# A change to a kernel

A Trainium2 kernel in Tile for eight cores. Each change is traced through the code before it is run; then its result is given, and at the end why.

## The inputs

From the reference program:

~~~python
D_MODEL = 1024
BATCH = 1
SEQ = 2048
DEPTH = 1
GRID_W = 64
CTX_LEN = 256
D_MIX = D_MODEL
RET_HEADS = 4
RET_DK = 128
RET_DV = 128
RET_W = RET_HEADS * RET_DV
RET_CHUNK = 128
ATT_HEADS = 8
ATT_KV_HEADS = 2
ATT_DH = 64
ATT_W = ATT_HEADS * ATT_DH
ATT_BLOCK = 128
WINDOW = 128
ROPE_BASE = 10000.0
EPS = 1e-6
NEG = -1e30
SPLIT_SIZES = (RET_HEADS * RET_DK, RET_HEADS * RET_DK, RET_W, RET_W,
               ATT_W, ATT_KV_HEADS * ATT_DH, ATT_KV_HEADS * ATT_DH, ATT_W)
IN_COLS = 4 * RET_W + 2 * ATT_W + 2 * ATT_KV_HEADS * ATT_DH
kernel_name = "hymba_retention_swa_sink_prefix_dit"
_drawn_inputs = setup_float32
def setup_float32(seed: int = 0) -> dict:
    key = jax.random.key(0)
    ks = jax.random.split(key, 12)
    f32 = jnp.float32
    x = jax.random.normal(ks[0], (BATCH, SEQ, D_MODEL), f32)
    c = jax.random.normal(ks[1], (BATCH, D_MODEL), f32)
    ctx = jax.random.normal(ks[2], (BATCH, CTX_LEN, D_MODEL), f32)
    c_ctx = jax.random.normal(ks[3], (D_MODEL,), f32)
    w_ada = jax.random.normal(ks[4], (DEPTH, D_MODEL, 3 * D_MODEL), f32) * (0.5 * D_MODEL ** -0.5)
    b_ada = jax.random.normal(ks[5], (DEPTH, 3 * D_MODEL), f32) * 0.02
    w_in = jax.random.normal(ks[6], (DEPTH, D_MODEL, IN_COLS), f32) * (D_MODEL ** -0.5)
    base_logit = jnp.log(2.0 ** (5.0 + jnp.arange(RET_HEADS, dtype=f32)) - 1.0)
    ret_decay_logit = base_logit[None, None, :] + 0.1 * jax.random.normal(ks[7], (DEPTH, 2, RET_HEADS), f32)
    ret_gn_w = 1.0 + 0.02 * jax.random.normal(ks[8], (DEPTH, RET_W), f32)
    att_sink = 0.5 * jax.random.normal(ks[9], (DEPTH, ATT_HEADS), f32)
    w_out = jax.random.normal(ks[10], (DEPTH, D_MIX, D_MODEL), f32) * (D_MIX ** -0.5)
    final_norm_w = 1.0 + 0.02 * jax.random.normal(ks[11], (D_MODEL,), f32)
    return {"x": x, "c": c, "ctx": ctx, "c_ctx": c_ctx, "w_ada": w_ada, "b_ada": b_ada,
            "w_in": w_in, "ret_decay_logit": ret_decay_logit, "ret_gn_w": ret_gn_w,
            "att_sink": att_sink, "w_out": w_out, "final_norm_w": final_norm_w}
def setup_float32(seed=0):
    import zlib
    import numpy as np
    out = dict(_drawn_inputs(seed))
    spreads = {}
    factors = {'ctx': 3.282, 'b_ada': 3.832, 'ret_gn_w': 8.0, 'att_sink': 8.0, 'final_norm_w': 2.826}
    for name, (base, spread) in spreads.items():
        noise = np.random.default_rng([zlib.crc32(name.encode()), seed]).standard_normal(out[name].shape)
        drawn = base * np.exp(spread * noise) if base else spread * noise
        out[name] = __import__('jax').numpy.asarray(drawn.astype(out[name].dtype))
    for name, factor in factors.items():
        out[name] = (out[name] * factor).astype(out[name].dtype)
    return out
def setup_inputs():
    return {k: jnp.asarray(v).astype(jnp.bfloat16) for k, v in setup_float32(0).items()}
~~~

## The kernel

This version passes the check below.

~~~python
import numpy as np
import ml_dtypes
import concourse.bass as bass
from concourse import mybir
F32 = mybir.dt.float32
BF = mybir.dt.bfloat16
AF = mybir.ActivationFunctionType
ALU = mybir.AluOpType
AX8 = ("core_a", "core_b", "hbm")
GROUPS = [list(range(8))]
EPS = 1e-6
NEG = -1e30
CQ, CK, CV, CG, CAQ, CAK, CAV, CAG = 0, 512, 1024, 1536, 2048, 2560, 2688, 2816
def input_shard_spec():
    return {
        "x": (None, AX8, None),
        "w_ada": (None, None, AX8),
        "b_ada": (None, AX8),
    }
def _rope_tables():
    pos = np.arange(2048)
    rows, cols = (pos // 64).astype(np.float64), (pos % 64).astype(np.float64)
    def ang(nf):
        inv = 10000.0 ** (-np.arange(nf) / nf)
        return np.concatenate([rows[:, None] * inv, cols[:, None] * inv], axis=-1)
    ar, aa = ang(32), ang(16)
    s = 64.0 ** -0.5
    parts = [
        np.cos(ar), np.sin(ar), -np.sin(ar),
        np.cos(aa) * s, np.sin(aa) * s, -np.sin(aa) * s,
        np.cos(aa), np.sin(aa), -np.sin(aa),
    ]
    t = np.concatenate(parts, axis=-1)
    t = t.reshape(8, 2, 128, t.shape[-1]).transpose(0, 2, 1, 3)
    return np.ascontiguousarray(t).astype(ml_dtypes.bfloat16)
def _mask_tables():
    m = np.zeros((8, 128, 2, 640), np.float32)
    u = np.zeros((8, 128, 2, 2, 128), np.float32)
    i = np.arange(128)[:, None]
    j = np.arange(128)[None, :]
    for c in range(8):
        for b in range(2):
            blk = 2 * c + b
            m[c, :, b, 256:384] = np.where((j >= i) & (blk > 0), 0.0, NEG)
            m[c, :, b, 512:640] = np.where((j <= i) & (blk < 15), 0.0, NEG)
            u[c, :, b, 0] = np.where((i >= j) & (blk > 0), 3e38, 0.0)
            u[c, :, b, 1] = np.where((i <= j) & (blk < 15), 3e38, 0.0)
    t = np.concatenate([m, u.reshape(8, 128, 2, 256)], axis=-1)
    return t.astype(ml_dtypes.bfloat16)
def _small_tables():
    p = np.arange(128, dtype=np.float32)
    t = np.zeros((8, 128, 18), np.float32)
    for c in range(8):
        for tt in range(2):
            for h in range(4):
                t[c, :, tt * 8 + h] = 255 - (128 * tt + p)
                t[c, :, tt * 8 + 4 + h] = 128 * tt + p
            t[c, :, 16 + tt] = (128 * tt + p) if c >= 4 else 255 - (128 * tt + p)
    return t
def kernel(tc, ins, outs):
    nc = tc.nc
    ET = mybir.EngineType
    from contextlib import ExitStack
    pid = nc.partition_id()
    with ExitStack() as st:
        st.enter_context(tc.manual_schedule(engines={ET.PE, ET.Activation, ET.DVE, ET.SP}))
        _body(tc, nc, pid, ins, outs, st)
def _body(tc, nc, pid, ins, outs, st):
    x, ctx = ins["x"], ins["ctx"]
    w_in = ins["w_in"][0].rearrange("(k p) n -> p k n", p=128)
    w_out = ins["w_out"][0].rearrange("(k p) n -> p k n", p=128)
    out = outs[0]
    rope_d = nc.inline_tensor(_rope_tables(), name="rope_tab")
    mask_d = nc.inline_tensor(_mask_tables(), name="mask_tab")
    small_d = nc.inline_tensor(_small_tables(), name="small_tab")
    ident_d = nc.inline_tensor(np.eye(128).astype(ml_dtypes.bfloat16), name="ident_tab")
    P1 = st.enter_context(tc.tile_pool(name="per", bufs=1))
    WK = st.enter_context(tc.tile_pool(name="work", bufs=2))
    PSM = st.enter_context(tc.tile_pool(name="psm", bufs=2, space=bass.MemoryType.PSUM))
    PSS = st.enter_context(tc.tile_pool(name="pss", bufs=2, space=bass.MemoryType.PSUM))
    PST = st.enter_context(tc.tile_pool(name="pst", bufs=2, space=bass.MemoryType.PSUM))
    def mm_tile(shape, dt=F32):
        return PSM.tile(shape, dt, name="mm", tag="mm")
    def tp_tile(shape, dt=BF):
        return PST.tile(shape, dt, name="tp", tag="tp")
    c2 = P1.tile([16, 128], BF, name="c2")
    wada = P1.tile([128, 8, 384], BF, name="wada", tag="w_ag")
    wada_d = ins["w_ada"][0].rearrange("(k p) n -> p k n", p=128)
    ident = P1.tile([128, 128], BF, name="ident")
    lgt = P1.tile([128, 8], BF, name="lgt")
    bada = P1.tile([2, 384], BF, name="bada")
    xt = P1.tile([128, 2, 1024], BF, name="xt")
    x_d = x[0].rearrange("(t p) d -> p t d", p=128)
    nc.sync.dma_start(out=c2[0:8, :], in_=ins["c"][0].rearrange("(k d) -> k d", d=128))
    nc.scalar.dma_start(out=c2[8:16, :], in_=ins["c_ctx"][:].rearrange("(k d) -> k d", d=128))
    nc.sync.dma_start(out=wada[:, 0:4, :], in_=wada_d[:, 0:4, :])
    nc.scalar.dma_start(out=ident[:], in_=ident_d[:])
    nc.sync.dma_start(out=xt[:, 0, :], in_=x_d[:, 0, :])
    nc.scalar.preload_act_table_set("natural_log_exp_and_others")
    nc.sync.dma_start(out=wada[:, 4:8, :], in_=wada_d[:, 4:8, :])
    nc.sync.dma_start(out=bada[:], in_=ins["b_ada"][0:1, :].broadcast_to([2, 384]))
    nc.sync.dma_start(out=xt[:, 1, :], in_=x_d[:, 1, :])
    nc.sync.dma_start(out=lgt[:], in_=ins["ret_decay_logit"][:].rearrange("a d h -> a (d h)").broadcast_to([128, 8]))
    W = {}
    def load_w(name, c0, n):
        w = P1.tile([128, 8, n], BF, name="w_" + name, tag="w_" + name)
        d = nc.sync.dma_start(out=w[:], in_=w_in[:, :, c0:c0 + n])
        W[name] = w
        return d
    load_w("akv", CAK, 256)
    wz = P1.tile([128, 512], BF, name="wz", tag="kvx")
    nc.vector.memset(wz[:], 0.0)
    lnsc = P1.tile([128, 1], F32, name="lnsc")
    nc.vector.memset(lnsc[:], float(-0.5 * np.log(128.0)))
    mhalf = P1.tile([128, 4], F32, name="mhalf")
    nc.vector.memset(mhalf[:], -0.5)
    eps_t = P1.tile([128, 1], F32, name="eps_t")
    nc.vector.memset(eps_t[:], EPS)
    ones2 = P1.tile([2, 128], BF, name="ones2")
    nc.vector.memset(ones2[:], 0.0)
    nc.vector.memset(ones2[0:1, :], 1.0)
    kTa = P1.tile([128, 2, 4, 128], BF, name="kTa")
    ckTa = P1.tile([128, 2, 256], BF, name="ckTa")
    for kk in (kTa[:].rearrange("p g b f -> p g (b f)"), ckTa[:]):
        nc.gpsimd.memset(kk[0:64, 1, :], 0.0)
        nc.gpsimd.memset(kk[0:1, 1, :], 1.0)
        nc.gpsimd.memset(kk[64:128, 0, :], 0.0)
        nc.gpsimd.memset(kk[64:65, 0, :], 1.0)
    va = P1.tile([128, 6, 2, 65], BF, name="va")
    nc.gpsimd.memset(va[:, :, :, 64:65], 1.0)
    qa = P1.tile([128, 2, 8, 128], BF, name="qa")
    nc.gpsimd.memset(qa[:], 0.0)
    dif = P1.tile([128, 384], F32, name="dif")
    nc.gpsimd.iota(dif[:], pattern=[[1, 384]], base=-128, channel_multiplier=-1, allow_small_or_imprecise_dtypes=True)
    iq = P1.tile([128, 2, 256], F32, name="iq")
    nc.gpsimd.iota(iq[:, 0, :], pattern=[[1, 256]], base=1, channel_multiplier=0, allow_small_or_imprecise_dtypes=True)
    nc.gpsimd.iota(iq[:, 1, :], pattern=[[-1, 256]], base=256, channel_multiplier=0, allow_small_or_imprecise_dtypes=True)
    wps = mm_tile([128, 512])
    for i in range(18):
        nc.tensor.matmul(wps[:], lhsT=wz[:, 0:128], rhs=wz[:], start=True, stop=True)
    cs = P1.tile([16, 128], BF, name="cs")
    ce = WK.tile([16, 128], F32, name="sl_e")
    nc.scalar.activation(ce[:], c2[:], AF.Exp, scale=-1.0)
    cl = WK.tile([16, 128], F32, name="sl_l")
    nc.scalar.activation(cl[:], ce[:], AF.Ln, bias=1.0)
    cg = WK.tile([16, 128], BF, name="sl_s")
    nc.scalar.activation(cg[:], cl[:], AF.Exp, scale=-1.0)
    nc.vector.tensor_mul(cs[:], c2[:], cg[:])
    csT_ps = mm_tile([128, 16], BF)
    nc.tensor.transpose(csT_ps[:], cs[:], ident[0:16, 0:16])
    csT = P1.tile([128, 2, 8], BF, name="csT")
    nc.vector.tensor_copy(csT[:].rearrange("p a k -> p (a k)"), csT_ps[:])
    ada_ps = mm_tile([2, 384])
    for k in range(8):
        nc.tensor.matmul(ada_ps[:], lhsT=csT[:, :, k], rhs=wada[:, k, :], start=(k == 0), stop=(k == 7))
    ada_my = P1.tile([2, 384], BF, name="ada_my")
    gate_ins = nc.vector.tensor_add(ada_my[:], ada_ps[:], bada[:])
    ada_all = P1.tile([2, 8, 384], BF, name="ada_all", tag="kvall")
    with tc.collective(replica_groups=GROUPS, shared_outs=[ada_all[:]], sems=1, stream="ada") as cc:
        (rs,) = cc.sems
        inc = cc.remote_dma_broadcast_einops(ada_all[:], ada_my[:], remote_sem=rs, repeat="R p f -> S p R f")
        cc.wait_inc(rs, inc, acquire=[ada_all[:]])
    adaf = ada_all[:].rearrange("p r f -> p (r f)")
    rope = P1.tile([128, 2, 384], BF, name="rope")
    d0 = nc.sync.dma_start(out=rope[:], in_=rope_d[bass.ds(pid, 1)].rearrange("a p t n -> p (a t) n"))
    tc.add_manual_dep(d0.ins, gate_ins.ins.name,
                      mybir.DependencyInfo(mybir.DependencyClass.Sync, mybir.DependencyReason.DATA), reason="ada first")
    wkv = P1.tile([128, 8, 1024], BF, name="wkv", tag="bigA")
    W["rk"], W["rv"] = wkv[:, :, 0:512], wkv[:, :, 512:1024]
    nc.sync.dma_start(out=W["rk"], in_=w_in[:, :, CK:CK + 512])
    small = P1.tile([128, 18], F32, name="small")
    nc.sync.dma_start(out=small[:], in_=small_d[bass.ds(pid, 1), :, :].rearrange("a p n -> p (a n)"))
    nc.sync.dma_start(out=W["rv"], in_=w_in[:, :, CV:CV + 512])
    ct = P1.tile([128, 2, 1024], BF, name="ct", tag="s_ct")
    ctx_d = ctx[0].rearrange("(t p) d -> p t d", p=128)
    nc.sync.dma_start(out=ct[:], in_=ctx_d)
    wqq = P1.tile([128, 8, 1024], BF, name="wqq", tag="bigB")
    W["aq"], W["rq"] = wqq[:, :, 0:512], wqq[:, :, 512:1024]
    nc.sync.dma_start(out=W["aq"], in_=w_in[:, :, CAQ:CAQ + 512])
    hsel = (pid % 4) * 128
    wc = P1.tile([128, 8, 256], BF, name="wc")
    nc.sync.dma_start(out=wc[:, :, 0:128], in_=w_in[:, :, bass.ds(hsel + CK, 128)])
    nc.sync.dma_start(out=wc[:, :, 128:256], in_=w_in[:, :, bass.ds(hsel + CV, 128)])
    nc.sync.dma_start(out=W["rq"], in_=w_in[:, :, CQ:CQ + 512])
    masks = P1.tile([128, 2, 896], BF, name="masks")
    nc.sync.dma_start(out=masks[:], in_=mask_d[bass.ds(pid, 1)].rearrange("a p t n -> p (a t) n"))
    sink = P1.tile([128, 8], BF, name="sink")
    nc.sync.dma_start(out=sink[:], in_=ins["att_sink"][:].broadcast_to([128, 8]))
    load_w("ag", CAG, 512)
    load_w("rg", CG, 512)
    gnw = P1.tile([128, 4], BF, name="gnw")
    nc.sync.dma_start(out=gnw[:], in_=ins["ret_gn_w"][0].rearrange("(k p) -> p k", p=128))
    wo = P1.tile([128, 8, 1024], BF, name="wo")
    nc.sync.dma_start(out=wo[:], in_=w_out)
    fnw = P1.tile([128, 1024], BF, name="fnw")
    nc.sync.dma_start(out=fnw[:], in_=ins["final_norm_w"][:].unsqueeze(0).broadcast_to([128, 1024]))
    def rstd_of(ms, n):
        r = WK.tile([128, n], F32, name="rs_r%d" % n, bufs=4)
        nc.gpsimd.tensor_scalar(out=r[:], in0=ms, scalar1=EPS, scalar2=None, op0=ALU.add)
        nc.gpsimd.tensor_tensor(out=r[:], in0=r[:], in1=mhalf[:, 0:n], op=ALU.pow)
        return r
    def normed(src, t, dve=False):
        sq = WK.tile([128, 1024], BF, name="sq", tag="xn", bufs=4)
        ss = WK.tile([128, 1], F32, name="ss", bufs=4)
        if dve:
            nc.vector.tensor_tensor_reduce(out=sq[:], in0=src[:, t, :], in1=src[:, t, :], scale=1.0, scalar=0.0,
                                           op0=ALU.mult, op1=ALU.add, accum_out=ss[:])
        else:
            nc.scalar.activation(sq[:], src[:, t, :], AF.Square, accum_out=ss[:])
        l = WK.tile([128, 1], F32, name="rs_l", bufs=4)
        nc.scalar.activation(l[:], ss[:], AF.Ln, bias=eps_t[:], scale=1.0 / 1024)
        r = WK.tile([128, 1], F32, name="rs_e", bufs=4)
        nc.scalar.activation(r[:], l[:], AF.Exp, scale=-0.5)
        xn = WK.tile([128, 1024], BF, name="xn", tag="xn", bufs=4)
        nc.vector.tensor_scalar(out=xn[:], in0=src[:, t, :], scalar1=r[:], scalar2=None, op0=ALU.mult)
        return xn
    def transp8(ps, xn):
        for k in range(8):
            nc.tensor.transpose(ps[:, k, :], xn[:, 128 * k:128 * k + 128], ident[:])
    hps = [PSS.tile([128, 8, 128], BF, name="ps_hT", tag="S") for t in range(2)]
    for t in range(2):
        xn = normed(xt, t, dve=(t == 1))
        transp8(hps[t], xn)
    adaT_ps = mm_tile([128, 16, 2], BF)
    for b in range(16):
        nc.tensor.transpose(adaT_ps[:, b, :], adaf[:, 128 * b:128 * b + 128], ident[0:2, 0:2])
    adaT = P1.tile([128, 16, 2], F32, name="adaT")
    nc.vector.tensor_scalar(out=adaT[:, 8:16, :], in0=adaT_ps[:, 8:16, :], scalar1=1.0, scalar2=None, op0=ALU.add)
    nc.vector.tensor_copy(adaT[:, 0:8, :], adaT_ps[:, 0:8, :])
    hT = P1.tile([128, 8, 256], BF, name="hT", tag="hT")
    hcT = P1.tile([128, 8, 256], BF, name="hcT", tag="s_hcT")
    KO = (0, 5, 1, 6, 2, 7, 3, 4)
    def modulate(ps, dst, t, j):
        for k in KO:
            o = dst[:, k, 128 * t:128 * t + 128]
            if k < 5:
                nc.vector.tensor_scalar(out=o, in0=ps[:, k, :], scalar1=adaT[:, 8 + k, j:j + 1],
                                        scalar2=adaT[:, k, j:j + 1], op0=ALU.mult, op1=ALU.add)
            else:
                nc.scalar.activation(o, ps[:, k, :], AF.Identity, scale=adaT[:, 8 + k, j:j + 1],
                                     bias=adaT[:, k, j:j + 1])
    for t in range(2):
        modulate(hps[t], hT, t, 0)
    def proj(name, t, n):
        ps = mm_tile([128, n])
        for k in KO:
            nc.tensor.matmul(ps[:], lhsT=hT[:, k, 128 * t:128 * t + 128], rhs=W[name][:, k, 0:n],
                             start=(k == KO[0]), stop=(k == KO[-1]))
        return ps
    def evac(ps, n):
        ev = WK.tile([128, n], BF, name="ev", tag="ev", bufs=5)
        nc.scalar.copy(ev[:], ps[:])
        return ev
    def rope_apply(dst, src, t, H, d, o):
        cos = rope[:, t, o:o + d].unsqueeze(1).unsqueeze(1).broadcast_to([128, H, 2, d])
        sn = rope[:, t, o + d:o + 3 * d].rearrange("p (s f) -> p s f", s=2).unsqueeze(1).broadcast_to([128, H, 2, d])
        a = WK.tile([128, H, 2, d], BF, name="ra", tag="ra")
        b = WK.tile([128, H, 2, d], BF, name="rb", tag="rb")
        nc.vector.tensor_mul(a[:], src, cos)
        nc.vector.tensor_mul(b[:], src, sn)
        nc.vector.tensor_add(dst[:, :, 0, :], a[:, :, 0, :], b[:, :, 1, :])
        nc.vector.tensor_add(dst[:, :, 1, :], a[:, :, 1, :], b[:, :, 0, :])
    kvx = P1.tile([128, 512], BF, name="kvx", tag="kvx")
    krs = []
    for t in range(2):
        ps = proj("akv", t, 256)
        ev = evac(ps, 256)
        kr = WK.tile([128, 2, 2, 32], BF, name="kr")
        rope_apply(kr[:], ev[:, 0:128].rearrange("p (h s f) -> p h s f", h=2, s=2), t, 2, 32, 288)
        nc.vector.tensor_copy(kvx[:, 256 + 128 * t:384 + 128 * t], ev[:, 128:256])
        krs.append(kr)
    rk = P1.tile([128, 2, 512], BF, name="rk")
    rv = P1.tile([128, 2, 512], BF, name="rv")
    rkT = P1.tile([128, 4, 256], BF, name="rkT")
    def rk_rope(t, ev):
        rope_apply(rk[:, t, :].rearrange("p (h s f) -> p h s f", h=4, s=2),
                   ev[:].rearrange("p (h s f) -> p h s f", h=4, s=2), t, 4, 64, 0)
    def rk_T(t):
        tp = tp_tile([128, 4, 128])
        for h in range(4):
            nc.tensor.transpose(tp[:, h, :], rk[:, t, 128 * h:128 * h + 128], ident[:])
        nc.scalar.copy(rkT[:, :, 128 * t:128 * t + 128], tp[:])
    ps = proj("rk", 0, 512)
    tp = tp_tile([128, 256])
    for t in range(2):
        nc.tensor.transpose(tp[:, 128 * t:128 * t + 128], krs[t][:].rearrange("p h s f -> p (h s f)"), ident[:])
    nc.vector.tensor_copy(kvx[:, 0:256], tp[:])
    gateb = P1.tile([128, 1024], BF, name="gateb")
    for n in range(2):
        g_ps = mm_tile([128, 512])
        nc.tensor.matmul(g_ps[:], lhsT=ones2[:], rhs=adaf[:, 2048 + 512 * n:2048 + 512 * n + 512], start=True, stop=True)
        nc.scalar.copy(gateb[:, 512 * n:512 * n + 512], g_ps[:])
    kvall = P1.tile([128, 8, 512], BF, name="kvall", tag="kvall")
    with tc.collective(replica_groups=GROUPS, shared_outs=[kvall[:]], sems=1, stream="kv") as cc:
        (rs,) = cc.sems
        inc = cc.remote_dma_broadcast_einops(kvall[:], kvx[:], remote_sem=rs, repeat="R p f -> S p R f")
        cc.wait_inc(rs, inc, acquire=[kvall[:]])
    rk_rope(0, evac(ps, 512))
    for g in range(2):
        lo = 64 * g
        nc.vector.tensor_copy(kTa[lo:lo + 64, g, 1:3, :].rearrange("p b f -> p (b f)"), kvx[lo:lo + 64, 0:256])
    nc.vector.tensor_copy(va[:, 3:5, :, 0:64], kvx[:, 256:512].rearrange("p (b g f) -> p b g f", b=2, g=2))
    ps = proj("rv", 0, 512)
    nc.scalar.copy(rv[:, 0, :], ps[:])
    cxn = [normed(ct, 0)]
    ps = proj("rk", 1, 512)
    rk_T(0)
    rk_rope(1, evac(ps, 512))
    lg = P1.tile([128, 8], F32, name="lg")
    ab = P1.tile([128, 8], F32, name="lg_ab")
    nc.scalar.activation(ab[:], lgt[:], AF.Abs)
    e1 = P1.tile([128, 8], F32, name="lg_e")
    nc.scalar.activation(e1[:], ab[:], AF.Exp, scale=-1.0)
    l1 = P1.tile([128, 8], F32, name="lg_l")
    nc.scalar.activation(l1[:], e1[:], AF.Ln, bias=1.0)
    mn = P1.tile([128, 8], F32, name="lg_m")
    nc.vector.tensor_scalar(out=mn[:], in0=lgt[:], scalar1=0.0, scalar2=None, op0=ALU.min)
    nc.vector.tensor_sub(lg[:], mn[:], l1[:])
    dkt = P1.tile([128, 2, 8], F32, name="dkt")
    nc.vector.tensor_mul(dkt[:], small[:, 0:16].rearrange("p (t n) -> p t n", t=2),
                         lg[:].unsqueeze(1).broadcast_to([128, 2, 8]))
    dk = P1.tile([128, 2, 8], BF, name="dk")
    nc.scalar.activation(dk[:], dkt[:], AF.Exp, bias=lnsc[:])
    lgr = P1.tile([128, 1], F32, name="lgr")
    nc.vector.tensor_copy(lgr[:], lg[:, bass.ds(pid, 1)])
    cw = P1.tile([128, 2], F32, name="cw")
    nc.scalar.activation(cw[:], small[:, 16:18], AF.Exp, scale=lgr[:], bias=lnsc[:])
    g256 = P1.tile([128, 1], F32, name="g256")
    nc.scalar.activation(g256[:], lgr[:], AF.Exp, scale=256.0)
    kd = P1.tile([128, 2, 2, 4, 128], BF, name="kd", tag="s_kd")
    def make_kd(t):
        for d in range(2):
            nc.vector.tensor_mul(kd[:, t, d], rk[:, t, :].rearrange("p (h f) -> p h f", h=4),
                                 dk[:, t, 4 * d:4 * d + 4].unsqueeze(2).broadcast_to([128, 4, 128]))
    make_kd(0)
    cxn.append(normed(ct, 1))
    ps = proj("rv", 1, 512)
    rk_T(1)
    nc.scalar.copy(rv[:, 1, :], ps[:])
    make_kd(1)
    cps = [PSS.tile([128, 8, 128], BF, name="ps_hT", tag="S") for t in range(2)]
    for t in range(2):
        transp8(cps[t], cxn[t])
    KV = P1.tile([128, 8, 128], BF, name="KV", tag="t2a")
    for d in range(2):
        ps = mm_tile([128, 4, 128])
        for h in range(4):
            for t in range(2):
                nc.tensor.matmul(ps[:, h, :], lhsT=kd[:, t, d, h, :], rhs=rv[:, t, 128 * h:128 * h + 128],
                                 start=(t == 0), stop=(t == 1))
        nc.scalar.copy(KV[:, 4 * d:4 * d + 4, :], ps[:])
    KVr = P1.tile([128, 8, 128], BF, name="KVr", tag="t2b")
    with tc.collective(replica_groups=GROUPS, shared_outs=[KVr[:]], sems=1, stream="st") as cc:
        (rs,) = cc.sems
        inc = cc.remote_dma_broadcast_einops(KVr[:], KV[:], remote_sem=rs, rearrange="R P S F -> S P R F")
        cc.wait_inc(rs, inc, acquire=[KVr[:]])
    for t in range(2):
        modulate(cps[t], hcT, t, 1)
    aqT = P1.tile([128, 4, 256], BF, name="aqT")
    def aq_rope(t, ev):
        qr = WK.tile([128, 4, 2, 2, 32], BF, name="qr")
        for g in range(2):
            rope_apply(qr[:, :, g], ev[:, 256 * g:256 * g + 256].rearrange("p (h s f) -> p h s f", h=4, s=2),
                       t, 4, 32, 192)
            nc.vector.tensor_copy(qa[:, t, 4 * g:4 * g + 4, 64 * g:64 * g + 64],
                                  qr[:, :, g].rearrange("p h s f -> p h (s f)"))
        return qr
    def aq_T(t, qr):
        tp = tp_tile([128, 4, 128])
        for i in range(4):
            nc.tensor.transpose(tp[:, i, :], qr[:, i].rearrange("p g s f -> p (g s f)"), ident[:])
        nc.scalar.copy(aqT[:, :, 128 * t:128 * t + 128], tp[:])
    ps = proj("aq", 0, 512)
    qr0 = aq_rope(0, evac(ps, 512))
    ps = proj("aq", 1, 512)
    qr1 = aq_rope(1, evac(ps, 512))
    aq_T(0, qr0)
    cps2 = mm_tile([128, 2, 256])
    for t in range(2):
        for k in range(8):
            nc.tensor.matmul(cps2[:, t, :], lhsT=hcT[:, k, 128 * t:128 * t + 128], rhs=wc[:, k, :],
                             start=(k == 0), stop=(k == 7))
    aq_T(1, qr1)
    ckd = P1.tile([128, 2, 128], BF, name="ckd")
    cvs = P1.tile([128, 2, 128], BF, name="cvs")
    for t in range(2):
        nc.scalar.activation(ckd[:, t, :], cps2[:, t, 0:128], AF.Copy, scale=cw[:, t:t + 1])
    nc.vector.tensor_copy(cvs[:], cps2[:, :, 128:256])
    ckps = mm_tile([128, 256])
    for k in range(8):
        nc.tensor.matmul(ckps[:], lhsT=W["akv"][:, k, 0:128], rhs=hcT[:, k, :], start=(k == 0), stop=(k == 7))
    s0_ps = mm_tile([128, 128])
    for t in range(2):
        nc.tensor.matmul(s0_ps[:], lhsT=ckd[:, t, :], rhs=cvs[:, t, :], start=(t == 0), stop=(t == 1))
    for g in range(2):
        lo = 64 * g
        nc.scalar.copy(ckTa[lo:lo + 64, g, :], ckps[lo:lo + 64, :])
    Rs = P1.tile([128, 8, 128], BF, name="Rs", tag="t2c")
    dirb = pid // 4
    def slot(i):
        return dirb * (7 - 2 * i) + i
    nc.vector.tensor_copy(Rs[:, bass.ds(slot(0), 1), :].rearrange("p a f -> p (a f)"), s0_ps[:])
    cvps = mm_tile([128, 2, 2, 64])
    for t in range(2):
        for k in range(8):
            nc.tensor.matmul(cvps[:, t], lhsT=hcT[:, k, 128 * t:128 * t + 128],
                             rhs=W["akv"][:, k, 128:256].rearrange("p (g f) -> p g f", g=2),
                             start=(k == 0), stop=(k == 7))
    nc.scalar.copy(va[:, 0:2, :, 0:64], cvps[:])
    prv, nxt = (pid + 7) % 8, (pid + 1) % 8
    for blk, src, ko, vo in ((0, prv, 128, 384), (3, nxt, 0, 256)):
        for g in range(2):
            lo = 64 * g
            nc.vector.tensor_copy(kTa[lo:lo + 64, g, blk, :],
                                  kvall[lo:lo + 64, bass.ds(src, 1), ko:ko + 128].rearrange("p a f -> p (a f)"))
        nc.vector.tensor_copy(va[:, 2 + blk, :, 0:64],
                              kvall[:, bass.ds(src, 1), vo:vo + 128].rearrange("p a (g f) -> p (a g) f", g=2))
    nsink = P1.tile([128, 8], F32, name="nsink")
    nc.vector.tensor_scalar(out=nsink[:], in0=sink[:], scalar1=-1.0, scalar2=None, op0=ALU.mult)
    DQ = P1.tile([128, 2, 4, 256], BF, name="DQ")
    def make_dq(h):
        for d in range(2):
            nc.scalar.activation(DQ[:, d, h, :], iq[:, d, :], AF.Exp, scale=lg[:, 4 * d + h:4 * d + h + 1])
    nms = [P1.tile([128, 8], F32, name="nm%d" % b) for b in range(2)]
    def pair_max(b, i):
        Ss = []
        for g in range(2):
            lo = 64 * g
            S = PSS.tile([128, 2, 512], F32, name="S", tag="S")
            q = aqT[lo:lo + 64, i, 128 * b:128 * b + 128]
            kk = kTa[lo:lo + 64, g].rearrange("p b f -> p (b f)")
            nc.tensor.matmul(S[:, 0, 0:256], lhsT=q, rhs=ckTa[lo:lo + 64, g, :], start=True, stop=True)
            nc.tensor.matmul(S[:, 0, 256:320], lhsT=q, rhs=kk[:, 128 * b:128 * b + 64], start=True, stop=True)
            nc.tensor.matmul(S[:, 1, 0:320], lhsT=q, rhs=kk[:, 128 * b + 64:128 * b + 384], start=True, stop=True)
            Ss.append(S)
        for g in range(2):
            h = i + 4 * g
            sS = WK.tile([128, 2, 320], BF, name="sS")
            nc.vector.tensor_tensor_reduce(
                out=sS[:], in0=Ss[g][:, :, 0:320], in1=masks[:, b, 0:640].rearrange("p (a f) -> p a f", a=2),
                scale=-1.0, scalar=nsink[:, h:h + 1], op0=ALU.add, op1=ALU.min, accum_out=nms[b][:, h:h + 1])
    qaTs = {}
    def q_aug(b):
        nc.vector.tensor_copy(qa[:, b, 0:4, 64:65], nms[b][:, 0:4].unsqueeze(2))
        nc.vector.tensor_copy(qa[:, b, 4:8, 0:1], nms[b][:, 4:8].unsqueeze(2))
        tp = tp_tile([128, 8, 128])
        for h in range(8):
            nc.tensor.transpose(tp[:, h, :], qa[:, b, h, :], ident[:])
        qT = WK.tile([128, 8, 128], BF, name="qaT")
        nc.scalar.copy(qT[:, 0:4], tp[:, 0:4])
        nc.vector.tensor_copy(qT[:, 4:8], tp[:, 4:8])
        qaTs[b] = qT
    rqT = P1.tile([128, 4, 256], BF, name="rqT")
    rqd = P1.tile([128, 2, 4, 256], BF, name="rqd")
    def rq_rope(t, ev):
        qr = WK.tile([128, 512], BF, name="rqr", tag="ev", bufs=5)
        rope_apply(qr[:].rearrange("p (h s f) -> p h s f", h=4, s=2),
                   ev[:].rearrange("p (h s f) -> p h s f", h=4, s=2), t, 4, 64, 0)
        return qr
    def rq_T(t, qr):
        tp = tp_tile([128, 4, 128])
        for h in range(4):
            nc.tensor.transpose(tp[:, h, :], qr[:, 128 * h:128 * h + 128], ident[:])
        nc.scalar.copy(rqT[:, :, 128 * t:128 * t + 128], tp[:])
    def make_rqd(t):
        for d in range(2):
            nc.vector.tensor_mul(rqd[:, d, :, 128 * t:128 * t + 128], rqT[:, :, 128 * t:128 * t + 128],
                                 DQ[:, d, :, 128 * t:128 * t + 128])
    sgr = P1.tile([128, 2, 512], BF, name="sgr")
    sga = P1.tile([128, 2, 512], BF, name="sga")
    def gate(name, dst, t):
        ps = proj(name, t, 512)
        th = WK.tile([128, 512], BF, name="th", tag="ev", bufs=5)
        nc.scalar.activation(th[:], ps[:], AF.Tanh, scale=0.5)
        nc.vector.scalar_tensor_tensor(out=dst[:, t, :], in0=th[:], scalar=1.0, in1=ps[:], op0=ALU.add, op1=ALU.mult)
    STs = P1.tile([128, 4, 2, 256], BF, name="STs", tag="hT")
    def make_st(h):
        ps = mm_tile([128, 2, 256])
        for jt in range(2):
            nc.tensor.matmul(ps[:, jt, :], lhsT=rkT[:, h, 128 * jt:128 * jt + 128], rhs=rqT[:, h, :], start=True, stop=True)
        for jt in range(2):
            nc.vector.tensor_mul(STs[:, h, jt, :], ps[:, jt, :], DT[:, h, 128 - 128 * jt:384 - 128 * jt])
    Ap = P1.tile([128, 384], F32, name="Ap")
    Bp = P1.tile([128, 384], F32, name="Bp")
    nc.vector.tensor_scalar(out=Ap[:], in0=dif[:], scalar1=0.0, scalar2=None, op0=ALU.max)
    nc.vector.tensor_scalar(out=Bp[:], in0=dif[:], scalar1=-1.0, scalar2=0.0, op0=ALU.mult, op1=ALU.max)
    DT = P1.tile([128, 4, 384], BF, name="DT")
    for h in range(4):
        t1 = WK.tile([128, 384], F32, name="dt1", tag="f2", bufs=2)
        nc.vector.tensor_scalar(out=t1[:], in0=Ap[:], scalar1=lg[:, h:h + 1], scalar2=None, op0=ALU.mult)
        t2 = WK.tile([128, 384], F32, name="dt2", tag="f2", bufs=2)
        nc.vector.scalar_tensor_tensor(out=t2[:], in0=Bp[:], scalar=lg[:, 4 + h:5 + h], in1=t1[:],
                                       op0=ALU.mult, op1=ALU.add)
        nc.scalar.activation(DT[:, h, :], t2[:], AF.Exp, bias=lnsc[:])
    nc.scalar.preload_act_table_set("exp_and_others")
    ps = proj("rq", 0, 512)
    qr0 = rq_rope(0, evac(ps, 512))
    pair_max(0, 0)
    make_dq(0)
    make_dq(1)
    ps = proj("rq", 1, 512)
    qr1 = rq_rope(1, evac(ps, 512))
    rq_T(0, qr0)
    pair_max(0, 1)
    make_dq(2)
    make_dq(3)
    gate("ag", sga, 0)
    rq_T(1, qr1)
    pair_max(0, 2)
    make_rqd(0)
    gate("ag", sga, 1)
    pair_max(0, 3)
    for i in range(7):
        nc.vector.scalar_tensor_tensor(
            out=Rs[:, bass.ds(slot(i + 1), 1), :].rearrange("p a f -> p (a f)"),
            in0=Rs[:, bass.ds(slot(i), 1), :].rearrange("p a f -> p (a f)"),
            scalar=g256[:],
            in1=KVr[:, bass.ds(slot(i), 1), :].rearrange("p a f -> p (a f)"),
            op0=ALU.mult, op1=ALU.add)
    Rm = P1.tile([128, 8, 128], BF, name="Rm", tag="t2a")
    with tc.collective(replica_groups=GROUPS, shared_outs=[Rm[:]], sems=1, stream="st") as cc:
        (rs,) = cc.sems
        inc = cc.remote_dma_broadcast_einops(Rm[:], Rs[:], remote_sem=rs, rearrange="R P S F -> S P R F")
        cc.wait_inc(rs, inc, acquire=[Rm[:]])
    gate("rg", sgr, 0)
    q_aug(0)
    pair_max(1, 0)
    make_rqd(1)
    gate("rg", sgr, 1)
    pair_max(1, 1)
    mx = P1.tile([128, 2, 1024], BF, name="mx", tag="s_ct")
    mT = P1.tile([128, 8, 256], BF, name="mT", tag="s_hcT")
    gnf = P1.tile([128, 4], F32, name="gnf")
    nc.vector.tensor_scalar(out=gnf[:], in0=gnw[:], scalar1=0.5, scalar2=None, op0=ALU.mult)
    def att_scores(b, g, j):
        S = mm_tile([128, 512])
        if j < 2:
            lhs = ckTa[:, g, 128 * j:128 * j + 128]
        else:
            lhs = kTa[:, g, b + j - 2, :]
        nc.tensor.matmul(S[:], lhsT=lhs, rhs=qaTs[b][:, 4 * g:4 * g + 4, :].rearrange("p h q -> p (h q)"),
                         start=True, stop=True)
        PT = WK.tile([128, 4, 128], BF, name="PT", bufs=10)
        nc.scalar.activation(PT[:].rearrange("p h q -> p (h q)"), S[:], AF.Exp)
        if j in (2, 4):
            e = 640 + (128 if j == 4 else 0)
            cap = masks[:, b, e:e + 128].unsqueeze(1).broadcast_to([128, 4, 128])
            nc.vector.tensor_tensor(out=PT[:], in0=PT[:], in1=cap, op=ALU.min)
        return PT
    def att_pv(b, g, PTs):
        o = tp_tile([128, 4, 65], F32)
        for h in range(4):
            for j in range(5):
                nc.tensor.matmul(o[:, h, :], lhsT=PTs[j][:, h, :], rhs=va[:, j if j < 2 else b + j, g, :],
                                 start=(j == 0), stop=(j == 4))
        return o
    def att_out(b, g, o):
        t1 = WK.tile([128, 4], F32, name="at1")
        mcol = qa[:, b, 4 * g:4 * g + 4, 64 - 64 * g:65 - 64 * g].rearrange("p h a -> p (h a)")
        nc.vector.tensor_add(t1[:], mcol, sink[:, 4 * g:4 * g + 4])
        e1 = WK.tile([128, 4], F32, name="ate")
        nc.scalar.activation(e1[:], t1[:], AF.Exp)
        dn = WK.tile([128, 4], F32, name="atd")
        nc.vector.tensor_add(dn[:], e1[:], o[:, :, 64])
        d2 = WK.tile([128, 4], F32, name="atd2")
        nc.vector.tensor_scalar(out=d2[:], in0=dn[:], scalar1=2.0, scalar2=None, op0=ALU.mult)
        ri = WK.tile([128, 4], F32, name="atr")
        nc.vector.reciprocal(ri[:], d2[:])
        ob = WK.tile([128, 4, 64], BF, name="ob")
        nc.vector.tensor_mul(ob[:], o[:, :, 0:64], ri[:].unsqueeze(2).broadcast_to([128, 4, 64]))
        nc.vector.tensor_mul(mx[:, b, 512 + 256 * g:768 + 256 * g], ob[:].rearrange("p h f -> p (h f)"),
                             sga[:, b, 256 * g:256 * g + 256])
    def ret_y(b):
        y = tp_tile([128, 4, 128], F32)
        for h in range(4):
            for jt in range(2):
                nc.tensor.matmul(y[:, h, :], lhsT=STs[:, h, jt, 128 * b:128 * b + 128],
                                 rhs=rv[:, jt, 128 * h:128 * h + 128], start=(jt == 0), stop=False)
            for d in range(2):
                nc.tensor.matmul(y[:, h, :], lhsT=rqd[:, d, h, 128 * b:128 * b + 128], rhs=Rm[:, 4 * d + h, :],
                                 start=False, stop=(d == 1))
        st6 = WK.tile([128, 4, 6], F32, name="st6")
        mv = WK.tile([128, 4, 2], F32, name="mv")
        for h in range(4):
            nc.vector.bn_stats(out=st6[:, h, :], in_=y[:, h, :])
            nc.vector.bn_aggr(out=mv[:, h, :], in_=st6[:, h, :])
        r = rstd_of(mv[:, :, 1], 4)
        return y, mv, r
    def ret_out(b, y, mv, r):
        yn = WK.tile([128, 4, 128], BF, name="yn")
        for h in range(4):
            nc.vector.tensor_scalar(out=yn[:, h, :], in0=y[:, h, :], scalar1=mv[:, h, 0:1], scalar2=r[:, h:h + 1],
                                    op0=ALU.subtract, op1=ALU.mult)
        nc.vector.tensor_mul(mx[:, b, 0:512], yn[:].rearrange("p h f -> p (h f)"), sgr[:, b, :])
    def mix_T(b, half):
        tp = tp_tile([128, 4, 128])
        for k in range(4):
            kk = 4 * half + k
            nc.tensor.transpose(tp[:, k, :], mx[:, b, 128 * kk:128 * kk + 128], ident[:])
        if half == 0:
            for k in range(4):
                nc.vector.tensor_scalar(out=mT[:, k, 128 * b:128 * b + 128], in0=tp[:, k, :],
                                        scalar1=gnf[:, k:k + 1], scalar2=None, op0=ALU.mult)
        else:
            nc.scalar.copy(mT[:, 4:8, 128 * b:128 * b + 128], tp[:])
    fin = P1.tile([128, 2, 1024], BF, name="fin", tag="s_kd")
    out_v = out[0].rearrange("(r t p) d -> p r t d", r=8, t=2)
    def out_proj(b):
        z = WK.tile([128, 1024], BF, name="z", tag="xn", bufs=4)
        zf = WK.tile([128, 1024], BF, name="zf", tag="xn", bufs=4)
        ss = WK.tile([128, 2], F32, name="fss")
        for n in range(2):
            sl = slice(512 * n, 512 * n + 512)
            ps = mm_tile([128, 512])
            for k in range(8):
                nc.tensor.matmul(ps[:], lhsT=mT[:, k, 128 * b:128 * b + 128], rhs=wo[:, k, sl],
                                 start=(k == 0), stop=(k == 7))
            t1 = WK.tile([128, 512], BF, name="zt", tag="ev", bufs=5)
            nc.vector.tensor_mul(t1[:], ps[:], gateb[:, sl])
            nc.vector.tensor_add(z[:, sl], t1[:], xt[:, b, sl])
            sq = WK.tile([128, 512], BF, name="zsq", tag="ev", bufs=5)
            nc.scalar.activation(sq[:], z[:, sl], AF.Square, scale=1.0 / 32, accum_out=ss[:, n:n + 1])
            nc.vector.tensor_mul(zf[:, sl], z[:, sl], fnw[:, sl])
        s1 = WK.tile([128, 1], F32, name="fs1")
        nc.vector.tensor_add(s1[:], ss[:, 0:1], ss[:, 1:2])
        return zf, rstd_of(s1[:], 1)
    def finish(b, zf, r):
        nc.vector.tensor_scalar(out=fin[:, b, :], in0=zf[:], scalar1=r[:], scalar2=None, op0=ALU.mult)
        every = P1.tile([128, 8, 1024], BF, name="every", tag="big" + "AB"[b])
        with tc.collective(replica_groups=GROUPS, shared_outs=[every[:]], sems=1, stream="o%d" % b) as cc:
            (rs,) = cc.sems
            inc = cc.remote_dma_broadcast_einops(every[:], fin[:, b, :], remote_sem=rs, repeat="R p f -> S p R f")
            cc.wait_inc(rs, inc, acquire=[every[:]])
        nc.sync.dma_start(out=out_v[:, :, b, :], in_=every[:])
    P00 = [att_scores(0, 0, j) for j in range(5)]
    make_st(0)
    make_st(1)
    pair_max(1, 2)
    P01 = [att_scores(0, 1, j) for j in range(3)]
    o00 = att_pv(0, 0, P00)
    pair_max(1, 3)
    P01 += [att_scores(0, 1, j) for j in range(3, 5)]
    make_st(2)
    make_st(3)
    att_out(0, 0, o00)
    q_aug(1)
    o01 = att_pv(0, 1, P01)
    att_out(0, 1, o01)
    y0 = ret_y(0)
    P10 = [att_scores(1, 0, j) for j in range(5)]
    mix_T(0, 1)
    ret_out(0, *y0)
    o10 = att_pv(1, 0, P10)
    P11 = [att_scores(1, 1, j) for j in range(2)]
    mix_T(0, 0)
    att_out(1, 0, o10)
    P11 += [att_scores(1, 1, j) for j in range(2, 5)]
    z0 = out_proj(0)
    finish(0, *z0)
    o11 = att_pv(1, 1, P11)
    att_out(1, 1, o11)
    y1 = ret_y(1)
    mix_T(1, 1)
    ret_out(1, *y1)
    mix_T(1, 0)
    z1 = out_proj(1)
    finish(1, *z1)
~~~

## The check

Each version is built for the chip and then run in the instruction-level simulator with its race detector on. The run must end, and the outputs must be finite and agree with the reference within bounds. A version can fail by a data race, a semaphore race, a deadlock, NaN or inf, wrong values, a read of memory that it has not written, or a refusal by the build. The simulator fills memory that was never written with NaN and refuses most reads of bytes that still belong to an earlier tile. Tile gives a tile its slot at its first write; tiles of one tag take their slots in the order in which the code first writes them, while other ready work may be reordered; a deadlock over slots is found when the kernel is built.

## Change 1, to the kernel above

~~~diff
--- before.py
+++ after.py
@@ -2,12 +2,14 @@
 import ml_dtypes
 import concourse.bass as bass
 from concourse import mybir
+from concourse.libnrt import PhysicalAddress, get_dma_mask_from_physical, logical_to_physical_core_id
 F32 = mybir.dt.float32
 BF = mybir.dt.bfloat16
 AF = mybir.ActivationFunctionType
 ALU = mybir.AluOpType
 AX8 = ("core_a", "core_b", "hbm")
 GROUPS = [list(range(8))]
+ARMS = 128
 EPS = 1e-6
 NEG = -1e30
 CQ, CK, CV, CG, CAQ, CAK, CAV, CAG = 0, 512, 1024, 1536, 2048, 2560, 2688, 2816
@@ -65,7 +67,17 @@
     with ExitStack() as st:
         st.enter_context(tc.manual_schedule(engines={ET.PE, ET.Activation, ET.DVE, ET.SP}))
         _body(tc, nc, pid, ins, outs, st)
+def _peer(arm, r):
+    return PhysicalAddress.from_phys(logical_to_physical_core_id(arm.logical - arm.logical % 8 + r))
+def _mask(src, dst):
+    return get_dma_mask_from_physical(src.phys % 128, dst.phys % 128)
+def _send(cc, arm, r, out_ap, in_ap, sem):
+    to = _peer(arm, r)
+    cc.remote_dma(out_ap, in_ap, remote_sem=sem, pid=to.pnc, routing_id=to.rid, dma_engine_mask=_mask(arm.pa, to))
+def _inc(arm, r):
+    return bin(_mask(_peer(arm, r), arm.pa)).count("1")
 def _body(tc, nc, pid, ins, outs, st):
+    ET = mybir.EngineType
     x, ctx = ins["x"], ins["ctx"]
     w_in = ins["w_in"][0].rearrange("(k p) n -> p k n", p=128)
     w_out = ins["w_out"][0].rearrange("(k p) n -> p k n", p=128)
@@ -155,7 +167,7 @@
         nc.tensor.matmul(ada_ps[:], lhsT=csT[:, :, k], rhs=wada[:, k, :], start=(k == 0), stop=(k == 7))
     ada_my = P1.tile([2, 384], BF, name="ada_my")
     gate_ins = nc.vector.tensor_add(ada_my[:], ada_ps[:], bada[:])
-    ada_all = P1.tile([2, 8, 384], BF, name="ada_all", tag="kvall")
+    ada_all = P1.tile([2, 8, 384], BF, name="ada_all")
     with tc.collective(replica_groups=GROUPS, shared_outs=[ada_all[:]], sems=1, stream="ada") as cc:
         (rs,) = cc.sems
         inc = cc.remote_dma_broadcast_einops(ada_all[:], ada_my[:], remote_sem=rs, repeat="R p f -> S p R f")
@@ -178,9 +190,6 @@
     W["aq"], W["rq"] = wqq[:, :, 0:512], wqq[:, :, 512:1024]
     nc.sync.dma_start(out=W["aq"], in_=w_in[:, :, CAQ:CAQ + 512])
     hsel = (pid % 4) * 128
-    wc = P1.tile([128, 8, 256], BF, name="wc")
-    nc.sync.dma_start(out=wc[:, :, 0:128], in_=w_in[:, :, bass.ds(hsel + CK, 128)])
-    nc.sync.dma_start(out=wc[:, :, 128:256], in_=w_in[:, :, bass.ds(hsel + CV, 128)])
     nc.sync.dma_start(out=W["rq"], in_=w_in[:, :, CQ:CQ + 512])
     masks = P1.tile([128, 2, 896], BF, name="masks")
     nc.sync.dma_start(out=masks[:], in_=mask_d[bass.ds(pid, 1)].rearrange("a p t n -> p (a t) n"))
@@ -216,8 +225,8 @@
         return xn
     def transp8(ps, xn):
         for k in range(8):
-            nc.tensor.transpose(ps[:, k, :], xn[:, 128 * k:128 * k + 128], ident[:])
-    hps = [PSS.tile([128, 8, 128], BF, name="ps_hT", tag="S") for t in range(2)]
+            nc.tensor.transpose(ps[:, k // 5, k, :], xn[:, 128 * k:128 * k + 128], ident[:])
+    hps = [PSS.tile([128, 2, 8, 128], BF, name="ps_hT", tag="S") for t in range(2)]
     for t in range(2):
         xn = normed(xt, t, dve=(t == 1))
         transp8(hps[t], xn)
@@ -234,10 +243,10 @@
         for k in KO:
             o = dst[:, k, 128 * t:128 * t + 128]
             if k < 5:
-                nc.vector.tensor_scalar(out=o, in0=ps[:, k, :], scalar1=adaT[:, 8 + k, j:j + 1],
+                nc.vector.tensor_scalar(out=o, in0=ps[:, 0, k, :], scalar1=adaT[:, 8 + k, j:j + 1],
                                         scalar2=adaT[:, k, j:j + 1], op0=ALU.mult, op1=ALU.add)
             else:
-                nc.scalar.activation(o, ps[:, k, :], AF.Identity, scale=adaT[:, 8 + k, j:j + 1],
+                nc.scalar.activation(o, ps[:, 1, k, :], AF.Identity, scale=adaT[:, 8 + k, j:j + 1],
                                      bias=adaT[:, k, j:j + 1])
     for t in range(2):
         modulate(hps[t], hT, t, 0)
@@ -260,14 +269,14 @@
         nc.vector.tensor_mul(b[:], src, sn)
         nc.vector.tensor_add(dst[:, :, 0, :], a[:, :, 0, :], b[:, :, 1, :])
         nc.vector.tensor_add(dst[:, :, 1, :], a[:, :, 1, :], b[:, :, 0, :])
-    kvx = P1.tile([128, 512], BF, name="kvx", tag="kvx")
+    kvx = P1.tile([128, 2, 2, 128], BF, name="kvx", tag="kvx")
     krs = []
     for t in range(2):
         ps = proj("akv", t, 256)
         ev = evac(ps, 256)
         kr = WK.tile([128, 2, 2, 32], BF, name="kr")
         rope_apply(kr[:], ev[:, 0:128].rearrange("p (h s f) -> p h s f", h=2, s=2), t, 2, 32, 288)
-        nc.vector.tensor_copy(kvx[:, 256 + 128 * t:384 + 128 * t], ev[:, 128:256])
+        nc.vector.tensor_copy(kvx[:, t, 1, :], ev[:, 128:256])
         krs.append(kr)
     rk = P1.tile([128, 2, 512], BF, name="rk")
     rv = P1.tile([128, 2, 512], BF, name="rv")
@@ -284,22 +293,25 @@
     tp = tp_tile([128, 256])
     for t in range(2):
         nc.tensor.transpose(tp[:, 128 * t:128 * t + 128], krs[t][:].rearrange("p h s f -> p (h s f)"), ident[:])
-    nc.vector.tensor_copy(kvx[:, 0:256], tp[:])
+    nc.vector.tensor_copy(kvx[:, :, 0, :], tp[:].rearrange("p (b f) -> p b f", b=2))
     gateb = P1.tile([128, 1024], BF, name="gateb")
     for n in range(2):
         g_ps = mm_tile([128, 512])
         nc.tensor.matmul(g_ps[:], lhsT=ones2[:], rhs=adaf[:, 2048 + 512 * n:2048 + 512 * n + 512], start=True, stop=True)
         nc.scalar.copy(gateb[:, 512 * n:512 * n + 512], g_ps[:])
-    kvall = P1.tile([128, 8, 512], BF, name="kvall", tag="kvall")
-    with tc.collective(replica_groups=GROUPS, shared_outs=[kvall[:]], sems=1, stream="kv") as cc:
+    halo = P1.tile([128, 2, 256], BF, name="halo")
+    with tc.collective(replica_groups=GROUPS, shared_outs=[halo[:]], sems=1, stream="kv") as cc:
         (rs,) = cc.sems
-        inc = cc.remote_dma_broadcast_einops(kvall[:], kvx[:], remote_sem=rs, repeat="R p f -> S p R f")
-        cc.wait_inc(rs, inc, acquire=[kvall[:]])
+        for arm in tc.SwitchCoreId([ET.Pool], n=ARMS):
+            r = arm.logical % 8
+            for b, to in ((0, (r + 7) % 8), (1, (r + 1) % 8)):
+                _send(cc, arm, to, halo[:, 1 - b, :], kvx[:, b].rearrange("p a f -> p (a f)"), rs)
+            cc.wait_inc(rs, _inc(arm, (r + 7) % 8) + _inc(arm, (r + 1) % 8), acquire=[halo[:]])
     rk_rope(0, evac(ps, 512))
     for g in range(2):
         lo = 64 * g
-        nc.vector.tensor_copy(kTa[lo:lo + 64, g, 1:3, :].rearrange("p b f -> p (b f)"), kvx[lo:lo + 64, 0:256])
-    nc.vector.tensor_copy(va[:, 3:5, :, 0:64], kvx[:, 256:512].rearrange("p (b g f) -> p b g f", b=2, g=2))
+        nc.vector.tensor_copy(kTa[lo:lo + 64, g, 1:3, :], kvx[lo:lo + 64, :, 0, :])
+    nc.vector.tensor_copy(va[:, 3:5, :, 0:64], kvx[:, :, 1, :].rearrange("p b (g f) -> p b g f", g=2))
     ps = proj("rv", 0, 512)
     nc.scalar.copy(rv[:, 0, :], ps[:])
     cxn = [normed(ct, 0)]
@@ -338,7 +350,7 @@
     rk_T(1)
     nc.scalar.copy(rv[:, 1, :], ps[:])
     make_kd(1)
-    cps = [PSS.tile([128, 8, 128], BF, name="ps_hT", tag="S") for t in range(2)]
+    cps = [PSS.tile([128, 2, 8, 128], BF, name="ps_hT", tag="S") for t in range(2)]
     for t in range(2):
         transp8(cps[t], cxn[t])
     KV = P1.tile([128, 8, 128], BF, name="KV", tag="t2a")
@@ -375,17 +387,18 @@
     ps = proj("aq", 1, 512)
     qr1 = aq_rope(1, evac(ps, 512))
     aq_T(0, qr0)
-    cps2 = mm_tile([128, 2, 256])
-    for t in range(2):
-        for k in range(8):
-            nc.tensor.matmul(cps2[:, t, :], lhsT=hcT[:, k, 128 * t:128 * t + 128], rhs=wc[:, k, :],
-                             start=(k == 0), stop=(k == 7))
+    cps2 = mm_tile([128, 2, 2, 128])
+    for n, w in ((0, "rk"), (1, "rv")):
+        for t in range(2):
+            for k in range(8):
+                nc.tensor.matmul(cps2[:, n, t, :], lhsT=hcT[:, k, 128 * t:128 * t + 128],
+                                 rhs=W[w][:, k, bass.ds(hsel, 128)], start=(k == 0), stop=(k == 7))
     aq_T(1, qr1)
     ckd = P1.tile([128, 2, 128], BF, name="ckd")
     cvs = P1.tile([128, 2, 128], BF, name="cvs")
     for t in range(2):
-        nc.scalar.activation(ckd[:, t, :], cps2[:, t, 0:128], AF.Copy, scale=cw[:, t:t + 1])
-    nc.vector.tensor_copy(cvs[:], cps2[:, :, 128:256])
+        nc.scalar.activation(ckd[:, t, :], cps2[:, 0, t, :], AF.Copy, scale=cw[:, t:t + 1])
+    nc.vector.tensor_copy(cvs[:], cps2[:, 1])
     ckps = mm_tile([128, 256])
     for k in range(8):
         nc.tensor.matmul(ckps[:], lhsT=W["akv"][:, k, 0:128], rhs=hcT[:, k, :], start=(k == 0), stop=(k == 7))
@@ -407,14 +420,11 @@
                              rhs=W["akv"][:, k, 128:256].rearrange("p (g f) -> p g f", g=2),
                              start=(k == 0), stop=(k == 7))
     nc.scalar.copy(va[:, 0:2, :, 0:64], cvps[:])
-    prv, nxt = (pid + 7) % 8, (pid + 1) % 8
-    for blk, src, ko, vo in ((0, prv, 128, 384), (3, nxt, 0, 256)):
+    for blk in range(2):
         for g in range(2):
             lo = 64 * g
-            nc.vector.tensor_copy(kTa[lo:lo + 64, g, blk, :],
-                                  kvall[lo:lo + 64, bass.ds(src, 1), ko:ko + 128].rearrange("p a f -> p (a f)"))
-        nc.vector.tensor_copy(va[:, 2 + blk, :, 0:64],
-                              kvall[:, bass.ds(src, 1), vo:vo + 128].rearrange("p a (g f) -> p (a g) f", g=2))
+            nc.vector.tensor_copy(kTa[lo:lo + 64, g, 3 * blk, :], halo[lo:lo + 64, blk, 0:128])
+        nc.vector.tensor_copy(va[:, 2 + 3 * blk, :, 0:64], halo[:, blk, 128:256].rearrange("p (g f) -> p g f", g=2))
     nsink = P1.tile([128, 8], F32, name="nsink")
     nc.vector.tensor_scalar(out=nsink[:], in0=sink[:], scalar1=-1.0, scalar2=None, op0=ALU.mult)
     DQ = P1.tile([128, 2, 4, 256], BF, name="DQ")
@@ -517,7 +527,7 @@
             scalar=g256[:],
             in1=KVr[:, bass.ds(slot(i), 1), :].rearrange("p a f -> p (a f)"),
             op0=ALU.mult, op1=ALU.add)
-    Rm = P1.tile([128, 8, 128], BF, name="Rm", tag="t2a")
+    Rm = P1.tile([128, 8, 128], BF, name="Rm")
     with tc.collective(replica_groups=GROUPS, shared_outs=[Rm[:]], sems=1, stream="st") as cc:
         (rs,) = cc.sems
         inc = cc.remote_dma_broadcast_einops(Rm[:], Rs[:], remote_sem=rs, rearrange="R P S F -> S P R F")
@@ -629,8 +639,11 @@
         every = P1.tile([128, 8, 1024], BF, name="every", tag="big" + "AB"[b])
         with tc.collective(replica_groups=GROUPS, shared_outs=[every[:]], sems=1, stream="o%d" % b) as cc:
             (rs,) = cc.sems
-            inc = cc.remote_dma_broadcast_einops(every[:], fin[:, b, :], remote_sem=rs, repeat="R p f -> S p R f")
-            cc.wait_inc(rs, inc, acquire=[every[:]])
+            for arm in tc.SwitchCoreId([ET.Pool], n=ARMS):
+                r = arm.logical % 8
+                _send(cc, arm, 0, every[:, r, :], fin[:, b, :], rs)
+                if r == 0:
+                    cc.wait_inc(rs, sum(_inc(arm, k) for k in range(8)), acquire=[every[:]])
         nc.sync.dma_start(out=out_v[:, :, b, :], in_=every[:])
     P00 = [att_scores(0, 0, j) for j in range(5)]
     make_st(0)
~~~

### Trace

1. The hunks in order.
 - Imports and `ARMS = 128`.
 - Helpers `_peer`, `_mask`, `_send`, `_inc`: per-arm remote DMA, a destination core, an engine mask, and a popcount for waits.
 - `ada_all` loses tag `kvall`.
 - `wc` and its two loads go.
 - `ps_hT` becomes `[128, 2, 8, 128]`; transposes write `ps[:, k // 5, k, :]`, and `modulate` reads index 0 on VectorE and index 1 on ScalarE.
 - `kvx` becomes `[128, 2, 2, 128]` (block, k/v, 128).
 - `kvall` becomes `halo [128, 2, 256]`, filled by two sends per core; the local `kTa` and `va` copies are re-indexed.
 - `cps2` becomes `[128, 2, 2, 128]`, with a run-time slice of `W["rk"]` and `W["rv"]`.
 - The neighbour copies read `halo`.
 - `Rm` loses tag `t2a`.
 - `finish`: the broadcast becomes a send to core 0, and the wait sits under `if r == 0`.

2. Space per partition. `kvall` was a slot of 8·512·2 = 8192 B, and `ada_all` alone now takes 8·384·2 = 6144 B. `wc` frees 8·256·2 = 4096 B. `halo` adds 1024 B and `Rm` adds 2048 B. The net is 6144 − 8192 − 4096 + 1024 + 2048 = −3072 B, so SBUF use shrinks.

3. PSUM. `ps_hT` is 2·8·128·2 = 4096 B, the size of `S` (`[128, 2, 512]` F32) on the same tag. The pools take 2·1 + 2·2 + 2·1 = 8 banks, which is all there are. Index `[0, k]` starts at 256k bytes: k = 0 at 0, k = 4 at 1024, both in the first bank. k = 5 goes to 2048 + 1280 and k = 7 to 2048 + 1792, in the second. Does any reader touch a slice that no transpose wrote? `if k < 5` reads `ps[:, 0, k, :]` and the else arm reads `ps[:, 1, k, :]`; k // 5 is 0 for 0..4 and 1 for 5..7, so each reader meets its writer. The split also keeps VectorE and ScalarE in different banks, which is what the Trainium skill's PSUM page asks of two engines.

4. `kvx`. For t = 0 and t = 1, `kvx[:, t, 1, :]` takes v from `ev[:, 128:256]`. Then `kvx[:, :, 0, :]` takes the 256 transposed key columns as (b, f). All four 128-column pieces are written before the collective. `kTa[..., 1:3, :]` is `[64, 2, 128]`, as is `kvx[lo:lo + 64, :, 0, :]`. `va[:, 3:5, :, 0:64]` is `[128, 2, 2, 64]`, as is the rearranged v. The earlier holder of tag `kvx`, `wz`, also has 1024 B and is last read by the warm-up matmuls.

5. Halo direction. Core 0 sends block 0 to core 7 at `halo[:, 1]` and block 1 to core 1 at `halo[:, 0]`. Core 3 sends block 0 to core 2 and block 1 to core 4. Core 7 sends block 0 to core 6 and block 1 to core 0. So core 3's `halo[:, 0]` holds core 2's last block and `halo[:, 1]` holds core 4's first. The copies put blk 0 into `kTa` block 0 and `va` slot 2, and blk 1 into `kTa` block 3 and `va` slot 5, as `prv` and `nxt` did. Keys are columns 0:128 and values 128:256, matching the flattened (a f). Both halves are written on every core.

6. Halo wait. Can the wait pass with only one neighbour's data in? It asks for `_inc(arm, (r + 7) % 8) + _inc(arm, (r + 1) % 8)`. `_inc` takes the mask from peer to self, and the peer sends with `_mask(arm.pa, to)` for the same pair. If a send raises the semaphore once per mask bit, the total is reached only when both have landed. How `remote_dma` counts increments is not printed; the lines agree with each other. Every core sends two and awaits two, so no core waits for a missing sender.

7. `cps2`. It is 2·2·128·4 = 2048 B, one bank. The groups run in order (0,0), (0,1), (1,0), (1,1), each finished before the next `start`. By the Trainium skill's PSUM page a start clears written bits across the bank, not data, so finished sums stay. `hsel` is 0, 128, 256 or 384; 384 + 128 = 512 fits `W["rk"]` and `W["rv"]`. Column `CK + hsel` is what `wc` loaded. Both weight tiles are loaded earlier and were already read by `proj("rk", ...)` and `proj("rv", ...)`. TensorE takes a run-time offset along the free dimension here; PE is among the manual engines, and the partition dimension is untouched. ScalarE reads `cps2[:, 0, t, :]` for keys, VectorE `cps2[:, 1]` for values: same contents as before.

8. `Rm` without a shared tag has its own bytes, and the broadcast covers it on every core. `ada_all` likewise is fully broadcast. Neither leaves an unwritten byte.

9. `finish`, senders. Each core runs `_send(cc, arm, 0, every[:, r, :], fin[:, b, :], rs)`. The destination is always core 0. Core 0 receives slots r = 0 to 7, its own included, and waits for `sum(_inc(arm, k) for k in range(8))`. On core 0, `every` is complete before the store. Cores 1 to 7 have no wait, and no increment comes to them, so this is no hang.

10. `finish`, the read after it. Who writes `every` on core 1? The only sends in this collective name core 0, and the old broadcast is removed. Yet `nc.sync.dma_start(out=out_v[:, :, b, :], in_=every[:])` stands outside the `if r == 0` and outside the arms, so cores 1 to 7 execute it too. It reads all 8·1024·2 = 16384 B per partition.

11. What lies there on core 1? For b = 0 the tag is `"big" + "AB"[0]`, that is `bigA`, whose earlier tile is `wkv [128, 8, 1024]`, the same 16384 B, filled with `W["rk"]` and `W["rv"]`. For b = 1 it is `bigB`, holding `wqq`. On core 1 no byte of the new tile is written, not even its own slot r = 1, since that goes to core 0's memory. The store reads bytes that still belong to `wkv`. The check says the simulator refuses such a read.

12. Could something make that read legal? `shared_outs=[every[:]]` declares the tile for the collective but moves no data to core 1, and `acquire=[every[:]]` appears only in the r = 0 arm. Whether the declaration alone passes ownership on the other cores is not printed. Were it to pass, cores 1 to 7 would still store weights as output; these are finite, so the failure would then be wrong values if those outputs are compared.

13. Weighing. The space, banks, halo routing and context projection hold. The fault in steps 10 and 11 does not depend on schedule: on seven of eight cores the final store for b = 0 reads `wkv` bytes under the name `every`, and b = 1 repeats it with `wqq`. It is met first at `finish(0)`. The forecast is a refused read of another tile's data; the main doubt is whether the declaration counts as a write and only core 0's output matters.

Verdict before the run: it reads memory that it has not written, or goes out of bounds (chance of passing: 17 in 100).

### Result

The version read memory that it had not written, or went out of bounds.

~~~text
concourse.bass_interp.WorkerFailure: Worker process crashed during simulation: 2 (exit code 1), 4 (exit code 1), 5 (exit code 1), 6 (exit code 1), 7 (exit code 1), 8 (exit code 1)
Worker 2 raised RuntimeError: Attempt to read data for sbuf tensor every_1657 (id: 221) accessed memory that's potentially conflicting with
- wkv_216 (line 180, id: 32)
(The other workers' errors are in this exception's `raised`, and on stderr.)
~~~

## Trying a fix

Steps 10 and 11 found this: `every_1657` is the `bigA` tile of `finish(0)`, and `wkv_216` is the earlier holder whose bytes worker 2's store reads. Every core stores the whole of `every`, so one repair is to deliver eight slices to each; restoring the broadcast does so for both b.

~~~diff
--- before.py
+++ after.py
@@ -640,9 +640,6 @@
         with tc.collective(replica_groups=GROUPS, shared_outs=[every[:]], sems=1, stream="o%d" % b) as cc:
             (rs,) = cc.sems
-            for arm in tc.SwitchCoreId([ET.Pool], n=ARMS):
-                r = arm.logical % 8
-                _send(cc, arm, 0, every[:, r, :], fin[:, b, :], rs)
-                if r == 0:
-                    cc.wait_inc(rs, sum(_inc(arm, k) for k in range(8)), acquire=[every[:]])
+            inc = cc.remote_dma_broadcast_einops(every[:], fin[:, b, :], remote_sem=rs, repeat="R p f -> S p R f")
+            cc.wait_inc(rs, inc, acquire=[every[:]])
         nc.sync.dma_start(out=out_v[:, :, b, :], in_=every[:])
     P00 = [att_scores(0, 0, j) for j in range(5)]
~~~

The push writes slots 0 to 7 on every core, and each store waits for the full count through `acquire=`. The form is that of the passing kernel, and no tile changes size. The crashed run got as far as `finish(0)`, which speaks for the halo exchange and `cps2`. What remains is a fault they hid: a miscounted halo increment reported as a race, or wrong values. That risk looks small beside the restored path. Chance of passing: 83 in 100.

The patched version passed the check.

The pass confirms that filling `every` on all cores ends the refused read, for both b; it was not run on a chip. The patch cures the fault but gives up one part of the change, the gather toward core 0. A guard on the store, so that only core 0 runs it, would also end the refused read without eight slices on each core; it is a repair only if core 0's `out` alone counts. The halo, `cps2` and PSUM hunks passed together, none tested alone.

## Why change 1 failed

The rule that decides is the checker's: most reads of bytes that still belong to an earlier tile are refused, this store's among them. Before the change, the broadcast wrote all eight slots of `every` on each core ahead of the same store. On a chip, the failing version's cores 1 to 7 would store weights to their `out` (not run); whether that spoils the result depends on which cores' `out` counts, which the code does not show.

The trace in hindsight. The forecast was right, for the right cause; steps 10 and 11 decided it.

Step 9 is false in "Cores 1 to 7 have no wait". A dependent after the join waits for the largest total announced in any arm, and the join pads the other arms up to it. So the store on cores 1 to 7 does wait, and the padding meets the count; its finding of no hang stands.

The result settles the doubt in step 12: `shared_outs=[every[:]]` did not make the tile readable there. The wrong values that step 12 holds possible are the same fault, which the restored broadcast of the patched version removes. Step 6 left the increment count per send as an assumption; the patched version, which keeps the halo sends, passed with it.

To carry over. When a broadcast is narrowed to sends toward one core, list every later read of the destination tile and check that, on each core that runs it, the bytes it reads have been written.
